# A change to a kernel

A Trainium2 kernel in Tile for eight cores. Each change is traced through the code before it is run; then its result is given, and at the end why.

## The inputs

From the reference program:

~~~python
D_MODEL = 1024
BATCH = 1
SEQ = 512
DEPTH = 2
HEAD_DIM = 64
N_SB_HEADS = 12
SB_WIDTH = N_SB_HEADS * HEAD_DIM
N_MEM_HEADS = 4
MEM_WIDTH = N_MEM_HEADS * HEAD_DIM
MEM_TOKENS = 256
MIX_WIDTH = SB_WIDTH + MEM_WIDTH
POOL_WINDOWS = (2, 4, 8, 16)
N_POOL_GROUPS = len(POOL_WINDOWS)
POOL_WIDTH = SB_WIDTH
POOL_GROUP = POOL_WIDTH // N_POOL_GROUPS
D_FF = -(-8 * D_MODEL // (3 * 256)) * 256
SB_BLOCK = 128
N_A_LAYERS = DEPTH // 2
N_B_LAYERS = DEPTH - N_A_LAYERS
EPS = 1e-6
kernel_name = "yoco_pool_stickbreak_hybrid"
_drawn_inputs = setup_float32
def setup_float32(seed: int = 0) -> dict:
    key = jax.random.key(0)
    ks = jax.random.split(key, 24)
    f32 = jnp.float32
    out_gain = (2.0 * DEPTH) ** -0.5
    def w(k, shape, fan_in, gain=1.0):
        return jax.random.normal(k, shape, f32) * (gain * fan_in ** -0.5)
    def g(k, shape):
        return 1.0 + 0.05 * jax.random.normal(k, shape, f32)
    na, nb = N_A_LAYERS, N_B_LAYERS
    return {
        "x": jax.random.normal(ks[0], (BATCH, SEQ, D_MODEL), f32),
        "mem": jax.random.normal(ks[1], (BATCH, MEM_TOKENS, D_MODEL), f32),
        "mem_norm": g(ks[2], (D_MODEL,)),
        "a_norm_mix": g(ks[3], (na, D_MODEL)),
        "a_w_in": w(ks[4], (na, D_MODEL, MIX_WIDTH), D_MODEL),
        "a_w_group": w(ks[5], (na, N_POOL_GROUPS, POOL_GROUP, POOL_GROUP), POOL_GROUP),
        "a_scale": g(ks[6], (na, POOL_WIDTH)),
        "a_w_mem_kv": w(ks[7], (na, D_MODEL, 2 * MEM_WIDTH), D_MODEL),
        "a_w_out": w(ks[8], (na, MIX_WIDTH, D_MODEL), MIX_WIDTH, out_gain),
        "a_norm_ffn": g(ks[9], (na, D_MODEL)),
        "a_w_gu": w(ks[10], (na, D_MODEL, 2 * D_FF), D_MODEL),
        "a_w_down": w(ks[11], (na, D_FF, D_MODEL), D_FF, out_gain),
        "kv_norm": g(ks[12], (D_MODEL,)),
        "w_kv": w(ks[13], (D_MODEL, 2 * SB_WIDTH), D_MODEL),
        "b_norm_mix": g(ks[14], (nb, D_MODEL)),
        "b_w_q": w(ks[15], (nb, D_MODEL, MIX_WIDTH), D_MODEL),
        "b_w_mem_kv": w(ks[16], (nb, D_MODEL, 2 * MEM_WIDTH), D_MODEL),
        "b_w_out": w(ks[17], (nb, MIX_WIDTH, D_MODEL), MIX_WIDTH, out_gain),
        "b_norm_ffn": g(ks[18], (nb, D_MODEL)),
        "b_w_gu": w(ks[19], (nb, D_MODEL, 2 * D_FF), D_MODEL),
        "b_w_down": w(ks[20], (nb, D_FF, D_MODEL), D_FF, out_gain),
        "final_norm": g(ks[21], (D_MODEL,)),
    }
def setup_float32(seed=0):
    import zlib
    import numpy as np
    out = dict(_drawn_inputs(seed))
    spreads = {}
    factors = {'mem_norm': 8.0,
     'a_norm_mix': 3.14,
     'a_scale': 2.838,
     'a_norm_ffn': 2.81,
     'kv_norm': 4.167,
     'b_norm_mix': 8.0,
     'b_norm_ffn': 3.206}
    for name, (base, spread) in spreads.items():
        noise = np.random.default_rng([zlib.crc32(name.encode()), seed]).standard_normal(out[name].shape)
        drawn = base * np.exp(spread * noise) if base else spread * noise
        out[name] = __import__('jax').numpy.asarray(drawn.astype(out[name].dtype))
    for name, factor in factors.items():
        out[name] = (out[name] * factor).astype(out[name].dtype)
    return out
def setup_inputs():
    return {k: jnp.asarray(v).astype(jnp.bfloat16) for k, v in setup_float32(0).items()}
~~~

## The kernel

This version passes the check below. Lines that stand in the diff are not repeated here, as marked.

~~~python
import numpy as np
import ml_dtypes
from concourse import mybir
import concourse.bass as bass
BF = mybir.dt.bfloat16
F32 = mybir.dt.float32
HF = mybir.dt.float16
ALU = mybir.AluOpType
ACT = mybir.ActivationFunctionType
AXL = mybir.AxisListType
ALL = [list(range(8))]
AX = ("core_a", "core_b", "hbm")
EPS = 1e-6
NEG = -30000.0
FT = (128, 128, 96)
def input_shard_spec():
    return {"a_w_down": (None, AX, None), "b_w_down": (None, AX, None)}
def _tables():
    bf = ml_dtypes.bfloat16
    common = np.zeros((128, 512), np.float32)
    i = np.arange(128)
    common[:, 0:128] = np.eye(128)
    common[:, 128:256] = -(i[:, None] > i[None, :]).astype(np.float32)
    common[:, 256:384] = -1.0
    common[:, 384:512] = 1.0
    band = np.zeros((8, 128, 400), np.float32)
    mask = np.zeros((8, 128, 16), np.float32)
    for c in range(8):
        g, half = c // 2, c % 2
        w = 2 ** (g + 1)
        t = np.arange(256)
        pos = t + 256 * half
        cnt = np.minimum(pos + 1, w)
        full = np.zeros((272, 256), np.float32)
        for tt in range(256):
            for d in range(w):
                src = tt - d
                if pos[tt] - d >= 0:
                    full[src + 16, tt] += 1.0 / cnt[tt]
            full[tt + 16, tt] -= 1.0
        band[c, :, 0:256] = full[16:144]
        band[c, :, 256:384] = full[144:272, 128:256]
        band[c, 0:16, 384:400] = full[0:16, 0:16]
        q = 16 * c + np.arange(16)
        mask[c] = np.where(i[:, None] < q[None, :], 0.0, NEG)
    return common.astype(bf), band.astype(bf), mask.astype(bf)
def kernel(tc, ins, outs):
    nc = tc.nc
    common_np, band_np, mask_np = _tables()
    common_d = nc.inline_tensor(common_np, name="tbl_common")
    band_d = nc.inline_tensor(band_np, name="tbl_band")
    mask_d = nc.inline_tensor(mask_np, name="tbl_mask")
    V, S, PE, G = nc.vector, nc.scalar, nc.tensor, nc.gpsimd
    def after(dma, inst):
        if inst is not None:
            tc.add_manual_dep(
                dma.ins,
                inst.ins.name,
                mybir.DependencyInfo(mybir.DependencyClass.Sync, mybir.DependencyReason.DATA),
                reason="hold a load back",
            )
    with (
# ... lines 63 to 70 stand in the diff
        pid = nc.sync.partition_id()
        grp = pid // 2
# ... lines 73 to 176 stand in the diff
            ps = psm.tile([128, 256], F32, name="sm")
            for k in range(8):
                PE.matmul(ps[:], mT[:, k, 128 * t : 128 * t + 128], wkvm[:, k].rearrange("p a b -> p (a b)"), start=k == 0, stop=k == 7)
            S.activation(kvs[:, t].rearrange("p a b -> p (a b)"), ps[:, 0:128], ACT.Copy, scale=rst[:, 2 + t : 3 + t])
            S.activation(mkvb[:, t, :], ps[:, 128:256], ACT.Copy, scale=rst[:, 2 + t : 3 + t])
        kTa = ap.tile([64, 256], HF, name="kTa")
        ps = psm.tile([64, 256], HF, name="sm")
# ... lines 184 to 226 stand in the diff
            sm = tp.tile([128, 1], F32, name="smx")
            rs = tp.tile([128, 1], F32, name="rsx")
            e = tp.tile([128, 256], F32, name="esm")
            pn = tp.tile([128, 256], HF, name="pn")
            V.tensor_reduce(mx[:], ps, axis=AXL.X, op=ALU.max)
            V.tensor_scalar(nb[:], mx[:], -scale, None, op0=ALU.mult)
            S.activation(e[:], ps, ACT.Exp, bias=nb[:], scale=scale, accum_out=sm[:])
            V.reciprocal(rs[:], sm[:])
            V.tensor_scalar(pn[:], e[:], rs[:], None, op0=ALU.mult)
            return pn
        for t in range(2):
            ps = psm.tile([128, 256], F32, name="sm")
            PE.matmul(ps[:], qT[:, 128 * t : 128 * t + 128], kTa[:], start=True, stop=True)
            pn = softmax_rows(ps[:], 0.125)
            pt = psm.tile([128, 2, 128], HF, name="sm")
            for j in range(2):
                PE.transpose(pt[:, j, :], pn[:, 128 * j : 128 * j + 128], id16[:])
            V.tensor_copy(prT[:, :, 128 * t : 128 * t + 128], pt[:])
# ... lines 245 to 257 stand in the diff
            ps = psm.tile([128, 32], F32, name="sm")
            for k in range(8):
                PE.matmul(ps[:], ones, sq[:, k, :], start=k == 0, stop=k == 7)
            r = tp.tile([128, 32], F32, name=f"r{s}")
            S.activation(r[:], ps[:], ACT.Ln, bias=eps[:], scale=1.0 / 1024)
            S.activation(r[:], r[:], ACT.Exp, scale=-0.5)
            res = []
            for j, g in enumerate(gs):
                xg = tp.tile([128, 8, 32], F32, name=f"xg{j}")
                V.tensor_tensor(xg[:], xT_[:], bc(gain[g], [128, 8, 32]), op=ALU.mult)
                h = tp.tile([128, 8, 32], dt, name=f"h{s}{j}{tag}", tag=f"h{s}{j}")
                V.tensor_tensor(h[:], xg[:], r.unsqueeze(1).to_broadcast([128, 8, 32]), op=ALU.mult)
                res.append(h)
            return res
        def proj(ps_out, w, kslice, rhs_of_k, nk=8):
            for k in range(nk):
                PE.matmul(ps_out, w[:, k, kslice], rhs_of_k(k), start=k == 0, stop=k == nk - 1)
        def gather_h(s, h, nm):
            dst = ap.tile([128, 8, 256], HF, name=f"hall{nm}{s}", tag=f"hall{s}")
            with tc.collective(replica_groups=ALL, shared_outs=[dst[:]], sems=1, stream=s) as cc:
                inc = cc.remote_dma_broadcast_einops(
                    dst[:], h.rearrange("p k t -> p (k t)"), remote_sem=cc.sems[0], repeat="R p f -> S p R f"
                )
                cc.wait_inc(cc.sems[0], inc, acquire=[dst[:]])
            return dst
        def ffn(s, nm, hall):
            actT = ap.tile([128, 3, 256], HF, name=f"actT{nm}{s}", tag=f"actT{s}")
# ... lines 285 to 291 stand in the diff
                            ps[0:sz, t, :], gu[nm][:, k, t, 128 * j : 128 * j + sz], hv[:, :, k, :], start=k == 0, stop=k == 7
                        )
                marks.append(mm)
                e = tp.tile([128, 256], F32, name="e")
                V.tensor_scalar(e[0:sz], ps[0:sz, 0, :], -40.0, None, op0=ALU.max)
                S.activation(e[0:sz], e[0:sz], ACT.Exp, scale=-1.0)
                S.activation(e[0:sz], e[0:sz], ACT.Ln, bias=1.0)
                S.activation(e[0:sz], e[0:sz], ACT.Exp, scale=-1.0)
                e1 = tp.tile([128, 256], F32, name="e1")
                V.tensor_tensor(e1[0:sz], e[0:sz], ps[0:sz, 0, :], op=ALU.mult)
# ... lines 302 to 308 stand in the diff
                            ps[:, mm_, :], wd[nm][0:sz, j, 128 * (m + mm_) : 128 * (m + mm_) + 128], actT[0:sz, j, :], start=j == 0, stop=j == 2
                        )
                o = dsend[:, :, m : m + 2, :].rearrange("p s m t -> p m s t")
                i = ps.rearrange("p m (s t) -> p m s t", s=8)
                if m % 4 == 0:
                    S.activation(o, i, ACT.Copy)
                else:
                    V.tensor_copy(o, i)
            drecv = ap.tile([128, 8, 256], HF, name=f"drecv{nm}{s}", tag=f"drecv{s}")
            with tc.collective(replica_groups=ALL, shared_outs=[drecv[:]], sems=1, stream=s) as cc:
                inc = cc.remote_dma_broadcast_einops(
                    drecv[:], dsend.rearrange("p s m t -> p s (m t)"), remote_sem=cc.sems[0], rearrange="R p S f -> S p R f"
                )
                cc.wait_inc(cc.sems[0], inc, acquire=[drecv[:]])
            return drecv, marks
        def fold(s, drecv, xprev, nm):
            ps = psm.tile([128, 8, 32], F32, name="sm")
            for r in range(8):
                PE.matmul(ps.rearrange("p a b -> p (a b)"), ident, drecv[:, r, :], start=r == 0, stop=r == 7)
            xn = ap.tile([128, 8, 32], F32, name=f"x{nm}{s}")
# ... lines 329 to 341 stand in the diff
        kTB = ap.tile([128, 2, 256], HF, name="kTB")
        mv = mkv_all.rearrange("p (g h) (t c) -> p g h t c", h=2, t=2)
        for pr in range(2):
            for t in range(2):
                kk = tp.tile([128, 2, 64], HF, name="kk")
                V.tensor_copy(kk[:], mv[:, 2 * pr : 2 * pr + 2, 0, t, 0:64])
                ps = psm.tile([128, 128], HF, name="sm")
                PE.transpose(ps[:], kk.rearrange("p a b -> p (a b)"), id16[:])
                V.tensor_copy(kTB[:, pr, 128 * t : 128 * t + 128], ps[:])
        vB = ap.tile([128, 2, 4, 64], HF, name="vB")
        for t in range(2):
            V.tensor_copy(vB[:, t], mv[:, :, 0, t, 64:128])
        mexp = ap.tile([128, 6, 2, 16], BF, name="mexp")
        V.tensor_copy(mexp.rearrange("p a b c -> p (a b) c"), mask.unsqueeze(1).to_broadcast([128, 12, 16]))
        qbd, qmb = [], []
        for s in range(2):
            t_ = ap.tile([128, 6, 2, 2, 16], HF, name=f"qbd{s}")
            V.memset(t_[:], 0.0)
            qbd.append(t_)
            t_ = ap.tile([128, 2, 2, 32], HF, name=f"qmb{s}")
            V.memset(t_[:], 0.0)
            qmb.append(t_)
# ... lines 364 to 370 stand in the diff
            dA.append(d)
            marks += mk
        for k in range(0, 8, 2):
            after(ld(out=wkv[:, k : k + 2, :], in_=kp(ins["w_kv"])[:, k : k + 2, :]), marks[0])
        for k in range(0, 8, 4):
# ... lines 376 to 382 stand in the diff
            x2.append(xn)
            hk, hq = norm(s, xn, ["kv_norm", "b_norm_mix"], "B")
            ps = psm.tile([128, 6, 32], F32, name="sm")
            for m in range(6):
                proj(ps[:, m, :], wkv, slice(128 * m, 128 * m + 128), lambda k: hk[:, k, :])
            ks = ap.tile([128, 16, 2, 6], HF, name=f"ks{s}")
            S.activation(ks.rearrange("p i b m -> p m b i"), ps.rearrange("p m (b i) -> p m b i", b=2), ACT.Copy)
            kall[s] = ap.tile([128, 8, 192], HF, name=f"kall{s}")
            with tc.collective(replica_groups=ALL, shared_outs=[kall[s][:]], sems=1, stream=s) as cc:
                inc = cc.remote_dma_broadcast_einops(
                    kall[s][:], ks.rearrange("p i b m -> p (i b m)"), remote_sem=cc.sems[0], repeat="R p f -> S p R f"
                )
                cc.wait_inc(cc.sems[0], inc, acquire=[kall[s][:]])
            ps = psm.tile([128, 6, 32], F32, name="sm")
            for m in range(6):
                proj(ps[:, m, :], wkv, slice(768 + 128 * m, 896 + 128 * m), lambda k: hk[:, k, :])
            vT = tp.tile([128, 6, 32], HF, name=f"vT{s}")
            S.activation(vT[:], ps[:], ACT.Copy)
            ps = psm.tile([32, 768], HF, name="sm")
            for m in range(6):
                PE.transpose(ps[:, 128 * m : 128 * m + 128], vT[:, m, :], id16[:])
            vs = ap.tile([32, 768], HF, name=f"vs{s}")
            V.tensor_copy(vs[:], ps[:])
            for b in range(2):
                vall[2 * s + b] = ap.tile([128, 768], HF, name=f"vall{2 * s + b}")
            with tc.collective(replica_groups=ALL, shared_outs=[vall[2 * s][:], vall[2 * s + 1][:]], sems=1, stream=s) as cc:
                inc = 0
                for b in range(2):
                    inc += cc.remote_dma_broadcast_einops(
                        vall[2 * s + b][:], vs[16 * b : 16 * b + 16, :], remote_sem=cc.sems[0], repeat="R p f -> S (R p) f"
                    )
                cc.wait_inc(cc.sems[0], inc, acquire=[vall[2 * s][:], vall[2 * s + 1][:]])
            ps = psm.tile([128, 8, 32], F32, name="sm")
            for m in range(8):
                proj(ps[:, m, :], wq, slice(128 * m, 128 * m + 128), lambda k: hq[:, k, :])
            for h in range(2):
                pp = slice(64 * h, 64 * h + 64)
                V.tensor_scalar(
                    qbd[s][pp, :, :, h, :], ps[pp, 0:6, :].rearrange("p m (b i) -> p m b i", b=2), 0.125, None, op0=ALU.mult
                )
                V.tensor_copy(qmb[s][pp, :, h, :], ps[pp, 6:8, :])
            oB = ap.tile([128, 8, 32], HF, name=f"oB{s}")
            ps = psm.tile([128, 256], F32, name="sm")
            for pr in range(2):
                PE.matmul(
                    ps[64 * pr : 64 * pr + 64, :], qmb[s][:, pr].rearrange("p a b -> p (a b)"), kTB[:, pr, :], start=True, stop=True
                )
            pn = softmax_rows(ps[:], 0.125)
            pt = psm.tile([128, 2, 128], HF, name="sm")
            for j in range(2):
                PE.transpose(pt[:, j, :], pn[:, 128 * j : 128 * j + 128], id16[:])
            pmT = tp.tile([128, 2, 128], HF, name=f"pmT{s}")
            V.tensor_copy(pmT[:], pt[:])
            ps = psm.tile([128, 2, 64], F32, name="sm")
            for pr in range(2):
                for j in range(2):
                    PE.matmul(
                        ps[:, pr, :], vB[:, j, 2 * pr : 2 * pr + 2, :].rearrange("p a b -> p (a b)"), pmT[:, j, 64 * pr : 64 * pr + 64],
                        start=j == 0, stop=j == 1,
                    )
            for h in range(2):
                pp = slice(64 * h, 64 * h + 64)
                V.tensor_copy(oB[pp, 6:8, :], ps[pp, :, 32 * h : 32 * h + 32])
            nkb = 2 * s + 2
            zs, sps, spbs, ws = [], [], [], []
# ... lines 448 to 454 stand in the diff
                        z[:, pr].rearrange("p a b -> p (a b)"),
                        kv4[:, :, kb % 2, pr],
                        qbd[s][:, pr, b0:2].rearrange("p a b c -> p (a b c)"),
                        start=pr == 0, stop=True, skip_group_check=True,
                    )
                if kb >= 2 * s:
                    PE.matmul(
                        z[:, :, 0, :], ident, mexp.rearrange("p a b c -> p a (b c)"), start=False, stop=True, skip_group_check=True
                    )
                zs.append(z)
                sp = tp.tile([128, 6, nb, 32], F32, name=f"sp{kb}", bufs=1)
                V.tensor_scalar(sp[:], z[:], 40.0, None, op0=ALU.min)
                S.activation(sp[:], sp[:], ACT.Exp)
                S.activation(sp[:], sp[:], ACT.Ln, bias=1.0)
                V.tensor_tensor(sp[:], sp[:], z[:], op=ALU.max)
                spb = tp.tile([128, 6, nb, 32], BF, name=f"spb{kb}", bufs=1)
                V.tensor_copy(spb[:], sp[:])
                sps.append(sp)
                spbs.append(spb)
            for kb in range(nkb):
                z = zs[kb]
                f2 = lambda a: a.rearrange("p a b c -> p (a b c)")
                PE.matmul(f2(z[:]), tri, f2(spbs[kb][:]), start=False, stop=True, skip_group_check=True)
                for k2 in range(kb + 1, nkb):
                    if k2 == nkb - 1:
                        PE.matmul(z[:, :, 1, :], nones, spbs[k2][:, :, 0, :], start=False, stop=True, skip_group_check=True)
                    else:
                        PE.matmul(f2(z[:]), nones, f2(spbs[k2][:]), start=False, stop=True, skip_group_check=True)
                V.tensor_tensor(sps[kb][:], z[:], sps[kb][:], op=ALU.subtract)
                w = tp.tile(list(z.shape), BF, name=f"w{kb}", bufs=1)
                S.activation(w[:], sps[kb][:], ACT.Exp)
                ws.append(w)
            ops = psm.tile([128, 6, 2, 32], F32, name="sm")
            for pr in range(6):
                for kb in range(nkb):
                    b0 = 1 if kb == nkb - 1 else 0
                    PE.matmul(
                        ops[:, pr, b0:2, :].rearrange("p a b -> p (a b)"),
                        vall[kb][:, 128 * pr : 128 * pr + 128],
                        ws[kb][:, pr].rearrange("p a b -> p (a b)"),
                        start=kb == 0, stop=kb == nkb - 1, skip_group_check=True,
                    )
            for h in range(2):
                pp = slice(64 * h, 64 * h + 64)
                V.tensor_copy(
                    oB[pp, 0:6, :].rearrange("p m (b i) -> p m b i", b=2), ops[pp, :, :, 16 * h : 16 * h + 16]
                )
            ps = psm.tile([128, 8, 32], F32, name="sm")
            for m in range(8):
                proj(ps[:, m, :], wob, slice(128 * m, 128 * m + 128), lambda k: oB[:, k, :])
            xn = ap.tile([128, 8, 32], F32, name=f"x3{s}")
            V.tensor_tensor(xn[:], ps[:], x2[s][:], op=ALU.add)
            x3.append(xn)
            (h,) = norm(s, xn, ["b_norm_ffn"], "C")
            hallB.append(gather_h(s, h, "B"))
        for s in range(2):
            d, _ = ffn(s, "b", hallB[s])
            dB.append(d)
        for s in range(2):
            xn = fold(s, dB[s], x3[s][:], "4")
            (y,) = norm(s, xn, ["final_norm"], "D", BF)
            ps = psm.tile([32, 1024], BF, name="sm")
            for k in range(8):
                PE.transpose(ps[:, 128 * k : 128 * k + 128], y[:, k, :], ident)
            yo = ap.tile([32, 1024], BF, name=f"yo{s}")
            V.tensor_copy(yo[:], ps[:])
            ya2 = ap.tile([128, 2, 1024], BF, name=f"ya{s}", tag=f"hall{s}")
            ya = [ya2[:, b, :] for b in range(2)]
            with tc.collective(replica_groups=ALL, shared_outs=[ya2[:]], sems=1, stream=s) as cc:
                inc = 0
                for b in range(2):
                    inc += cc.remote_dma_broadcast_einops(
                        ya[b], yo[16 * b : 16 * b + 16, :], remote_sem=cc.sems[0], repeat="R p f -> S (R p) f"
                    )
                cc.wait_inc(cc.sems[0], inc, acquire=[ya2[:]])
            for b in range(2):
                kb = 2 * s + b
                ld(out=outs[0][0, 128 * kb : 128 * kb + 128, :], in_=ya[b])
~~~

## The check

Each version is built for the chip and then run in the instruction-level simulator with its race detector on. The run must end, and the outputs must be finite and agree with the reference within bounds. A version can fail by a data race, a semaphore race, a deadlock, NaN or inf, wrong values, a read of memory that it has not written, or a refusal by the build. The simulator fills memory that was never written with NaN and refuses most reads of bytes that still belong to an earlier tile. Tile gives a tile its slot at its first write; tiles of one tag take their slots in the order in which the code first writes them, while other ready work may be reordered; a deadlock over slots is found when the kernel is built.

## Change 1, to the kernel above

~~~diff
--- before.py
+++ after.py
@@ -63,8 +63,7 @@
         tc.sbuf_pool(name="wts", bufs=1) as wp,
         tc.sbuf_pool(name="act", bufs=1) as ap,
         tc.sbuf_pool(name="tmp", bufs=2) as tp,
-        tc.psum_pool(name="pga", bufs=2) as pga,
-        tc.psum_pool(name="pz", bufs=4) as pz,
+        tc.psum_pool(name="pb", bufs=6) as pb,
         tc.psum_pool(name="psm", bufs=2) as psm,
     ):
         S.preload_act_table_set("natural_log_exp_and_others")
@@ -73,104 +72,114 @@
         half = pid % 2
         ld = nc.sync.dma_start
         com = wp.tile([128, 512], BF, name="com")
-        ld(out=com[:], in_=common_d[:, :])
         ident, tri = com[:, 0:128], com[:, 128:256]
         nones, ones = com[:, 256:384], com[:, 384:512]
         vt = wp.tile([64, 128], BF, name="vt")
         V.memset(vt[:], 0.0)
-        vecs = ["a_norm_mix", "mem_norm", "a_norm_ffn", "kv_norm", "b_norm_mix", "b_norm_ffn", "final_norm"]
+        vecs = ["a_norm_ffn", "kv_norm", "b_norm_mix", "b_norm_ffn", "final_norm"]
+        fgb = wp.tile([128, 16], BF, name="fgb")
         x = ins["x"][0]
         front = wp.tile([128, 8192], BF, name="front", tag="wq")
         xt = [front[:, 1024 * t : 1024 * t + 1024] for t in range(2)]
         mt = [front[:, 2048 + 1024 * t : 3072 + 1024 * t] for t in range(2)]
-        xe = wp.tile([80, 1024], BF, name="xe")
-        win = front[:, 4096:6144].rearrange("p (k n) -> p k n", k=8)
-        wkvm = front[:, 6144:8192].rearrange("p (k a n) -> p k a n", k=8, a=4)
+        wkvm = front[:, 4096:6144].rearrange("p (k a n) -> p k a n", k=8, a=4)
+        halo = front[0:16, 6144:7168]
+        xe = front[0:64, 7168:8192]
+        win = wp.tile([128, 8, 320], BF, name="win")
         wg = wp.tile([96, 2, 192], BF, name="wg")
         band = wp.tile([128, 400], BF, name="band")
         mask = wp.tile([128, 16], BF, name="mask")
-        woa = wp.tile([128, 8, 1024], BF, name="woa", tag="wo")
+        woa = wp.tile([128, 2, 1024], BF, name="woa")
         gu = {}
         wd = {}
+        pk = lambda w: w.rearrange("(p k) n -> p k n", k=8)
+        kp = lambda w: w.rearrange("(k p) n -> p k n", p=128)
+        row = lambda nm: ins[nm] if len(ins[nm].shape) == 1 else ins[nm][0]
         ld(out=xt[0], in_=x[bass.ds(half * 256, 128), :])
-        for n, nm in enumerate(vecs):
-            src = ins[nm] if len(ins[nm].shape) == 1 else ins[nm][0]
-            nc.scalar.dma_start(out=vt[8 * n : 8 * n + 8, :], in_=src.rearrange("(k p) -> k p", p=128))
-        ld(out=vt[56:57, :], in_=ins["a_scale"][:, bass.ds(grp * 192, 128)])
-        ld(out=vt[57:58, 0:64], in_=ins["a_scale"][:, bass.ds(grp * 192 + 128, 64)])
+        nc.scalar.dma_start(out=com[:], in_=common_d[:, :])
+        for n, nm in enumerate(("a_norm_mix", "mem_norm")):
+            nc.scalar.dma_start(out=fgb[:, 8 * n : 8 * n + 8], in_=row(nm).rearrange("(p k) -> p k", k=8))
         ld(out=xt[1], in_=x[bass.ds(half * 256 + 128, 128), :])
-        for t in range(2):
-            ld(out=mt[t], in_=ins["mem"][0, 128 * t : 128 * t + 128, :])
+        ld(out=halo, in_=x[bass.ds(half * 240, 16), :])
+        ld(out=win[:, :, 64:320], in_=pk(ins["a_w_in"][0])[:, :, bass.ds(grp * 192, 256)])
+        ld(out=win[:, :, 0:64], in_=pk(ins["a_w_in"][0])[:, :, bass.ds(grp * 64 + 768, 64)])
+        for t in range(2):
+            nc.scalar.dma_start(out=mt[t], in_=ins["mem"][0, 128 * t : 128 * t + 128, :])
+        for nm, o in (("a", 0), ("b", 2)):
+            src = pk(ins[f"{nm}_w_mem_kv"][0])
+            for j in range(2):
+                ld(out=wkvm[:, :, o + j, :], in_=src[:, :, bass.ds(grp * 64 + 256 * j, 64)])
+        ld(out=band[:], in_=band_d[bass.ds(pid, 1), :, :].rearrange("o p n -> (o p) n"))
+        ld(out=wg[:], in_=ins["a_w_group"][0, bass.ds(grp, 1), :, :].rearrange("o (t p) n -> p (o t) n", p=96))
+        ld(out=vt[40:41, :], in_=ins["a_scale"][:, bass.ds(grp * 192, 128)])
+        ld(out=vt[41:42, 0:64], in_=ins["a_scale"][:, bass.ds(grp * 192 + 128, 64)])
+        wo_src = ins["a_w_out"][0]
+        ld(out=woa[:, 0, :], in_=wo_src[bass.ds(grp * 192, 128), :])
+        ld(out=woa[0:64, 1, :], in_=wo_src[bass.ds(grp * 192 + 128, 64), :])
+        ld(out=woa[64:128, 1, :], in_=wo_src[bass.ds(grp * 64 + 768, 64), :])
         for kb in range(4):
             ld(out=xe[16 * kb : 16 * kb + 16, :], in_=x[bass.ds(pid * 16 + 128 * kb, 16), :])
-        ld(out=xe[64:80, :], in_=x[bass.ds(half * 240, 16), :])
-        kp = lambda w: w.rearrange("(k p) n -> p k n", p=128)
-        for nm, o in (("a", 0), ("b", 2)):
-            src = kp(ins[f"{nm}_w_mem_kv"][0])
-            for j in range(2):
-                ld(out=wkvm[:, :, o + j, :], in_=src[:, :, bass.ds(grp * 64 + 256 * j, 64)])
-        ld(out=win[:, :, 0:192], in_=kp(ins["a_w_in"][0])[:, :, bass.ds(grp * 192, 192)])
-        ld(out=win[:, :, 192:256], in_=kp(ins["a_w_in"][0])[:, :, bass.ds(grp * 64 + 768, 64)])
-        ld(out=band[:], in_=band_d[bass.ds(pid, 1), :, :].rearrange("o p n -> (o p) n"))
-        ld(out=wg[:], in_=ins["a_w_group"][0, bass.ds(grp, 1), :, :].rearrange("o (t p) n -> p (o t) n", p=96))
+        for n, nm in enumerate(vecs):
+            ld(out=vt[8 * n : 8 * n + 8, :], in_=row(nm).rearrange("(k p) -> k p", p=128))
         ld(out=mask[:], in_=mask_d[bass.ds(pid, 1), :, :].rearrange("o p n -> (o p) n"))
-        wo_src = ins["a_w_out"][0]
-        poolrows = wo_src[0:768, :].rearrange("(g r) n -> r g n", r=192)
-        woa_v = woa.rearrange("p (g t) n -> p g t n", t=2)
-        ld(out=woa_v[:, :, 0, :], in_=poolrows[0:128])
-        ld(out=woa_v[0:64, :, 1, :], in_=poolrows[128:192])
-        ld(out=woa_v[64:128, :, 1, :], in_=wo_src[768:1024, :].rearrange("(g r) n -> r g n", r=64))
-        def load_ffn(nm, dep=None):
+        def load_ffn(nm, dep=None, dep2=None):
             gu[nm] = wp.tile([128, 8, 2, 352], BF, name=f"gu{nm}")
             wd[nm] = wp.tile([128, 3, 1024], BF, name=f"wd{nm}")
             src = ins[f"{nm}_w_gu"][0].rearrange("(k p) (t n) -> p k t n", p=128, t=2)
-            for k in range(0, 8, 2):
-                for kk in (k, k + 1):
-                    after(ld(out=gu[nm][:, kk], in_=src[:, kk, :, bass.ds(pid * 352, 352)]), dep)
+            for k in range(8):
+                after(ld(out=gu[nm][:, k], in_=src[:, k, :, bass.ds(pid * 352, 352)]), dep if k < 4 else dep2)
             ds = ins[f"{nm}_w_down"][0]
-            after(ld(out=wd[nm][:, 0:2, :], in_=ds[0:256, :].rearrange("(j p) n -> p j n", p=128)), dep)
-            after(ld(out=wd[nm][0:96, 2, :], in_=ds[256:352, :]), dep)
+            after(ld(out=wd[nm][:, 0:2, :], in_=ds[0:256, :].rearrange("(j p) n -> p j n", p=128)), dep2)
+            after(ld(out=wd[nm][0:96, 2, :], in_=ds[256:352, :]), dep2)
         load_ffn("a")
         id16 = wp.tile([128, 128], HF, name="id16")
-        V.tensor_copy(id16[:], ident)
+        G.tensor_copy(id16[:], ident)
         eps = wp.tile([128, 1], F32, name="eps")
         V.memset(eps[:], EPS)
-        vps = psm.tile([128, 64], BF, name="sm")
-        PE.transpose(vps[:], vt[:], ident[0:64, 0:64])
-        gains = wp.tile([128, 64], F32, name="gains")
-        V.tensor_copy(gains[:], vps[:])
-        gain = {n: gains[:, 8 * j : 8 * j + 8] for j, n in enumerate(vecs)}
+        fg = wp.tile([128, 16], F32, name="fg")
+        V.tensor_copy(fg[:], fgb[:])
         bc = lambda a, shape: a.unsqueeze(len(a.shape)).to_broadcast(shape)
         stat = ap.tile([128, 5], F32, name="stat")
         rst = ap.tile([128, 5], F32, name="rst")
         xT = ap.tile([128, 8, 256], HF, name="xT", tag="drecv0")
         mT = ap.tile([128, 8, 256], HF, name="mT", tag="drecv1")
         hT = ap.tile([128, 8, 16], HF, name="hT")
-        xoT = ap.tile([128, 8, 64], F32, name="xoT")
         def rms_rows(src, rows, col):
             junk = tp.tile([128, 1024], BF, name="junk", bufs=1)
             S.activation(junk[0:rows], src, ACT.Square, accum_out=stat[0:rows, col : col + 1])
             S.activation(rst[0:rows, col : col + 1], stat[0:rows, col : col + 1], ACT.Ln, bias=eps[0:rows], scale=1.0 / 1024)
             S.activation(rst[0:rows, col : col + 1], rst[0:rows, col : col + 1], ACT.Exp, scale=-0.5)
         def flip(src, rows):
-            ps = pz.tile([128, 8, rows], BF, name="z")
-            for k in range(8):
-                PE.transpose(ps[:, k, :], src[:, 128 * k : 128 * k + 128], ident[0:rows, 0:rows])
+            ps = pb.tile([128, 8, rows], BF, name="big")
+            sv = src.rearrange("p (j k) -> p k j", k=8)
+            for k in range(8):
+                PE.transpose(ps[:, k, :], sv[:, k, :], ident[0:rows, 0:rows])
             return ps
         for t in range(2):
             ps = flip(xt[t], 128)
-            V.tensor_tensor(xT[:, :, 128 * t : 128 * t + 128], ps[:], bc(gain["a_norm_mix"], [128, 8, 128]), op=ALU.mult)
+            V.tensor_tensor(xT[:, :, 128 * t : 128 * t + 128], ps[:], bc(fg[:, 0:8], [128, 8, 128]), op=ALU.mult)
             rms_rows(xt[t], 128, t)
+        ps = flip(halo, 16)
+        V.tensor_tensor(hT[:], ps[:], bc(fg[:, 0:8], [128, 8, 16]), op=ALU.mult)
+        rms_rows(halo, 16, 4)
+        u = []
+        for t, (src, rows) in enumerate(((xT[:, :, 0:128], 128), (xT[:, :, 128:256], 128), (hT[:], 16))):
+            ps = pb.tile([rows, 256], F32, name="big")
+            for k in range(8):
+                PE.matmul(ps[:], src[:, k, :], win[:, k, 0:256], start=k == 0, stop=k == 7)
+            ut = ap.tile([rows, 256], HF, name=f"u{t}")
+            col = t if t < 2 else 4
+            S.activation(ut[:], ps[:], ACT.Copy, scale=rst[0:rows, col : col + 1])
+            u.append(ut)
         for t in range(2):
             ps = flip(mt[t], 128)
-            V.tensor_tensor(mT[:, :, 128 * t : 128 * t + 128], ps[:], bc(gain["mem_norm"], [128, 8, 128]), op=ALU.mult)
+            V.tensor_tensor(mT[:, :, 128 * t : 128 * t + 128], ps[:], bc(fg[:, 8:16], [128, 8, 128]), op=ALU.mult)
             rms_rows(mt[t], 128, 2 + t)
-        ps = flip(xe, 80)
-        V.tensor_tensor(hT[:], ps[:, :, 64:80], bc(gain["a_norm_mix"], [128, 8, 16]), op=ALU.mult)
-        S.activation(xoT[:], ps[:, :, 0:64], ACT.Copy)
-        halo = ap.tile([16, 1024], BF, name="halo")
-        ld(out=halo[:], in_=x[bass.ds(half * 240, 16), :])
-        rms_rows(halo[:], 16, 4)
+        qT = ap.tile([64, 256], HF, name="qT")
+        ps = psm.tile([64, 256], HF, name="sm")
+        for t in range(2):
+            PE.transpose(ps[:, 128 * t : 128 * t + 128], u[t][:, 0:64], id16[:])
+        V.tensor_copy(qT[:], ps[:])
         kvs = ap.tile([128, 2, 2, 64], HF, name="kvs")
         mkvb = ap.tile([128, 2, 128], HF, name="mkvb")
         for t in range(2):
@@ -184,43 +193,10 @@
         for t in range(2):
             PE.transpose(ps[:, 128 * t : 128 * t + 128], kvs[:, t, 0, :], id16[:])
         V.tensor_copy(kTa[:], ps[:])
-        mkv_all = ap.tile([128, 8, 256], HF, name="mkv_all")
-        with tc.collective(replica_groups=ALL, shared_outs=[mkv_all[:]], sems=1, stream="M") as cc:
-            inc = cc.remote_dma_broadcast_einops(
-                mkv_all[:], mkvb.rearrange("p a b -> p (a b)"), remote_sem=cc.sems[0], repeat="R p f -> S p R f"
-            )
-            cc.wait_inc(cc.sems[0], inc, acquire=[mkv_all[:]])
-        u = []
-        for t, (src, rows) in enumerate(((xT[:, :, 0:128], 128), (xT[:, :, 128:256], 128), (hT[:], 16))):
-            ps = psm.tile([rows, 256], F32, name="sm")
-            for k in range(8):
-                PE.matmul(ps[:], src[:, k, :], win[:, k, :], start=k == 0, stop=k == 7)
-            ut = ap.tile([rows, 256], HF, name=f"u{t}")
-            col = t if t < 2 else 4
-            S.activation(ut[:], ps[:], ACT.Copy, scale=rst[0:rows, col : col + 1])
-            u.append(ut)
-        qT = ap.tile([64, 256], HF, name="qT")
-        ps = psm.tile([64, 256], HF, name="sm")
-        for t in range(2):
-            PE.transpose(ps[:, 128 * t : 128 * t + 128], u[t][:, 192:256], id16[:])
-        V.tensor_copy(qT[:], ps[:])
-        send = ap.tile([128, 8, 2, 32], HF, name="sendA")
-        pT = ap.tile([96, 2, 256], HF, name="pooledT")
-        for c in range(2):
-            sl = slice(96 * c, 96 * c + 96)
-            ps = psm.tile([96, 256], F32, name="sm")
-            PE.matmul(ps[:], u[0][:, sl], band[:, 0:256], start=True, stop=False)
-            PE.matmul(ps[:, 128:256], u[1][:, sl], band[:, 256:384], start=False, stop=False)
-            PE.matmul(ps[:, 0:16], u[2][:, sl], band[0:16, 384:400], start=False, stop=True)
-            V.tensor_copy(pT[:, c, :], ps[:])
-        sview = lambda t: send[:, :, t, :].rearrange("p s (b i) -> p s b i", b=2)
+        slab = ap.tile([128, 2, 256], HF, name="slab")
+        prT = ap.tile([128, 2, 256], HF, name="prT")
+        sview = lambda a: a.rearrange("p (s b i) -> p s b i", b=2, s=8)
         pview = lambda a: a.rearrange("p (b s i) -> p s b i", b=2, s=8)
-        for t, (d0, dn) in enumerate(((0, 128), (128, 64))):
-            ps = psm.tile([dn, 256], F32, name="sm")
-            for c in range(2):
-                PE.matmul(ps[:], wg[:, c, d0 : d0 + dn], pT[:, c, :], start=c == 0, stop=c == 1)
-            V.tensor_scalar(sview(t)[0:dn], pview(ps[:]), gains[0:dn, 56 + t : 57 + t], None, op0=ALU.mult)
-        prT = ap.tile([128, 2, 256], HF, name="prT")
         def softmax_rows(ps, scale):
             mx = tp.tile([128, 1], F32, name="mx")
             nb = tp.tile([128, 1], F32, name="nb")
@@ -245,13 +221,52 @@
         ps = psm.tile([128, 256], F32, name="sm")
         for j in range(2):
             PE.matmul(ps[64:128, :], kvs[:, j, 1, :], prT[:, j, :], start=j == 0, stop=j == 1)
-        V.tensor_copy(sview(1)[64:128], pview(ps[64:128, :]))
-        oA = ap.tile([128, 8, 64], HF, name="oA")
-        with tc.collective(replica_groups=ALL, shared_outs=[oA[:]], sems=1, stream="M") as cc:
+        V.tensor_copy(sview(slab[64:128, 1]), pview(ps[64:128, :]))
+        vps = psm.tile([128, 64], BF, name="sm")
+        PE.transpose(vps[:], vt[:], ident[0:64, 0:64])
+        gains = wp.tile([128, 64], F32, name="gains")
+        V.tensor_copy(gains[:], vps[:])
+        gain = {n: gains[:, 8 * j : 8 * j + 8] for j, n in enumerate(vecs)}
+        pT = ap.tile([96, 2, 256], HF, name="pooledT")
+        for c in range(2):
+            sl = slice(64 + 96 * c, 160 + 96 * c)
+            ps = pb.tile([96, 256], F32, name="big")
+            PE.matmul(ps[:], u[0][:, sl], band[:, 0:256], start=True, stop=False)
+            PE.matmul(ps[:, 128:256], u[1][:, sl], band[:, 256:384], start=False, stop=False)
+            PE.matmul(ps[:, 0:16], u[2][:, sl], band[0:16, 384:400], start=False, stop=True)
+            V.tensor_copy(pT[:, c, :], ps[:])
+        for t, (d0, dn) in enumerate(((0, 128), (128, 64))):
+            ps = pb.tile([dn, 256], F32, name="big")
+            for c in range(2):
+                PE.matmul(ps[:], wg[:, c, d0 : d0 + dn], pT[:, c, :], start=c == 0, stop=c == 1)
+            V.tensor_scalar(sview(slab[0:dn, t]), pview(ps[:]), gains[0:dn, 40 + t : 41 + t], None, op0=ALU.mult)
+        xsend = ap.tile([128, 8, 8, 32], HF, name="xsend", tag="dsend0")
+        pss = [pb.tile([128, 2, 256], F32, name="big") for _ in range(4)]
+        for t in range(2):
+            for m in range(8):
+                PE.matmul(
+                    pss[m // 2][:, m % 2, :], woa[:, t, 128 * m : 128 * m + 128], slab[:, t, :],
+                    start=t == 0 and m % 2 == 0, stop=t == 1, skip_group_check=True,
+                )
+        for m in range(0, 8, 2):
+            o = xsend[:, :, m : m + 2, :].rearrange("p s m t -> p m s t")
+            i = pss[m // 2].rearrange("p m (s t) -> p m s t", s=8)
+            if m % 4 == 0:
+                S.activation(o, i, ACT.Copy)
+            else:
+                V.tensor_copy(o, i)
+        xrecv = ap.tile([128, 8, 256], HF, name="xrecv")
+        with tc.collective(replica_groups=ALL, shared_outs=[xrecv[:]], sems=1, stream="M") as cc:
             inc = cc.remote_dma_broadcast_einops(
-                oA[:], send.rearrange("p s t j -> p s (t j)"), remote_sem=cc.sems[0], rearrange="R p S f -> S p R f"
+                xrecv[:], xsend.rearrange("p s m t -> p s (m t)"), remote_sem=cc.sems[0], rearrange="R p S f -> S p R f"
             )
-            cc.wait_inc(cc.sems[0], inc, acquire=[oA[:]])
+            cc.wait_inc(cc.sems[0], inc, acquire=[xrecv[:]])
+        mkv_all = ap.tile([128, 8, 256], HF, name="mkv_all")
+        with tc.collective(replica_groups=ALL, shared_outs=[mkv_all[:]], sems=1, stream="M") as cc:
+            inc = cc.remote_dma_broadcast_einops(
+                mkv_all[:], mkvb.rearrange("p a b -> p (a b)"), remote_sem=cc.sems[0], repeat="R p f -> S p R f"
+            )
+            cc.wait_inc(cc.sems[0], inc, acquire=[mkv_all[:]])
         def norm(s, xT_, gs, tag, dt=HF):
             sq = tp.tile([128, 8, 32], BF, name="sq")
             S.activation(sq[:], xT_[:], ACT.Square)
@@ -285,7 +300,7 @@
             hv = hall.rearrange("p r (k t) -> p r k t", k=8)
             marks = []
             for j, sz in enumerate(FT):
-                ps = pga.tile([128, 2, 256], F32, name="ga")
+                ps = pb.tile([128, 2, 256], F32, name="big")
                 for t in range(2):
                     for k in range(8):
                         mm = PE.matmul(
@@ -302,7 +317,7 @@
                 V.tensor_tensor(actT[0:sz, j, :], e1[0:sz], ps[0:sz, 1, :], op=ALU.mult)
             dsend = ap.tile([128, 8, 8, 32], HF, name=f"dsend{nm}{s}", tag=f"dsend{s}")
             for m in range(0, 8, 2):
-                ps = pga.tile([128, 2, 256], F32, name="ga")
+                ps = pb.tile([128, 2, 256], F32, name="big")
                 for mm_ in range(2):
                     for j, sz in enumerate(FT):
                         PE.matmul(
@@ -329,13 +344,19 @@
             V.tensor_tensor(xn[:], ps[:], xprev, op=ALU.add)
             return xn
         x1, hallA = [], []
-        oAv = oA.rearrange("p r (t j) -> p r t j", t=2)
         for s in range(2):
             ps = psm.tile([128, 8, 32], F32, name="sm")
-            for m in range(8):
-                proj(ps[:, m, :], woa, slice(128 * m, 128 * m + 128), lambda k: oAv[:, 2 * (k // 2) + s, k % 2, :])
+            for n in range(4):
+                PE.matmul(
+                    ps.rearrange("p a b -> p (a b)"), ident, xrecv[:, 2 * n + s, :], start=n == 0, stop=False, skip_group_check=True
+                )
+            own = slice(32 * s, 32 * s + 32)
+            for k in range(8):
+                PE.matmul(
+                    ps[:, k, :], xe[own, 128 * k : 128 * k + 128], ident[own, own], start=False, stop=k == 7, skip_group_check=True
+                )
             xn = ap.tile([128, 8, 32], F32, name=f"x1{s}")
-            V.tensor_tensor(xn[:], ps[:], xoT[:, :, 32 * s : 32 * s + 32], op=ALU.add)
+            V.tensor_copy(xn[:], ps[:])
             x1.append(xn)
             (h,) = norm(s, xn, ["a_norm_ffn"], "A")
             hallA.append(gather_h(s, h, "A"))
@@ -364,7 +385,7 @@
         kall, vall = {}, {}
         wkv = wp.tile([128, 8, 1536], BF, name="wkv")
         wq = wp.tile([128, 8, 1024], BF, name="wq", tag="wq")
-        wob = wp.tile([128, 8, 1024], BF, name="wob", tag="wo")
+        wob = wp.tile([128, 8, 1024], BF, name="wob")
         dA, marks = [], []
         for s in range(2):
             d, mk = ffn(s, "a", hallA[s])
@@ -376,7 +397,7 @@
             after(ld(out=wq[:, k : k + 4, :], in_=kp(ins["b_w_q"][0])[:, k : k + 4, :]), marks[1])
         for k in range(0, 8, 4):
             after(ld(out=wob[:, k : k + 4, :], in_=kp(ins["b_w_out"][0])[:, k : k + 4, :]), marks[3])
-        load_ffn("b", marks[4])
+        load_ffn("b", marks[4], marks[4])
         hallB, x2, x3, dB = [], [], [], []
         for s in range(2):
             xn = fold(s, dA[s], x1[s][:], "2")
@@ -448,7 +469,7 @@
             for kb in range(nkb):
                 b0 = 1 if kb == nkb - 1 else 0
                 nb = 2 - b0
-                z = pz.tile([128, 6, nb, 32], F32, name="z")
+                z = pb.tile([128, 6, nb, 32], F32, name="big")
                 kv4 = kall[kb // 2].rearrange("p r (i b m) -> p (r i) b m", m=6, b=2)
                 for pr in range(6):
                     PE.matmul(
~~~

### Trace

1. The hunks in the diff's order.
 - Pools: `pga` (2) and `pz` (4) become `pb` (6); `psm` keeps 2.
 - Loads: `front` now holds `wkvm`, `halo`, `xe`; `win` becomes its own [128,8,320]; `woa` shrinks to [128,2,1024] with no tag; `fgb`/`fg` are added; several loads move to the scalar queue; `vt` has five vectors; `id16` is made on GpSimd.
 - `flip` uses strided columns, and the projections move ahead of the memory part.
 - The `mkv_all` collective moves; `send`, `oA`, `xoT` go; `slab`, `xsend` (tag `dsend0`), `pss`, `xrecv` arrive.
 - `ffn` and `z` take tag `big`.
 - `x1` is a sum over `xrecv` plus a transpose of `xe`.
 - `wob` loses tag `wo`; `load_ffn` takes a second dependency.

2. PSUM. The largest tiles are `[128, 8, 128]` BF, 2048 B, and `[128, 2, 256]` F32, 2048 B: one bank each. 6 + 2 = 8 banks. `pss` holds four of six; for s=1 four `z` tiles live together, while the other matmul outputs of that stretch use `psm`. The held `pss` tiles are read by copies that need no further `big` slot, and the four `z` tiles fit in the six, so no cycle over slots forms.

3. Does the new feature order agree? `sv[:, k, :]` picks columns 8j+k, so partition j holds feature 8j+k. `fgb` is `"(p k) -> p k"`, and `win` and `wkvm` use `pk`, also row 8p+k. For k=0, 3, 7 and p=127 the rows are 1016, 1019, 1023 on every side. Agreement.

4. `win` columns: 64:320 take 256 columns from grp*192; at grp=3 that is 576:832, inside 1024. 0:64 takes the memory queries. Matmuls read 0:256, `qT` reads u 0:64, and the pooled slices are 64:160 and 160:256. The extra 64 columns are not read. The two writes do not overlap.

5. Gains: five vectors fill `vt` rows 0:40, a_scale rows 40 and 41, and the read is `gains[0:dn, 40 + t : 41 + t]`. For t=1 only 64 partitions are read. `norm` is given only names that remain in `vecs`. `vt` is zeroed first, so the transpose reads no unwritten byte.

6. Operands: `G.tensor_copy(id16[:], ident)` is SBUF to SBUF, so the Trainium skill's bar of GpSimd from PSUM does not touch it. Scalar-queue loads use static offsets, so they need no `pid` value from the sync engine.

7. `pss` accumulation. For t=0, m=0 has start and clears the bits of the whole bank; m=1 has no start and overwrites columns 256:512; at t=1 both halves add. The Trainium skill's PSUM page gives exactly this rule: bits cleared for the bank, overwriting where clear. m=6 and 7 behave alike in the fourth bank.

8. Who fills `slab`? [0:128,0] and [0:64,1] come from the pooled loop, [64:128,1] from attention. `woa` has rows grp*192+0:128, then 128:192, then 768+64*grp: matching rows. All are written before the matmuls.

9. Receiver: the slab column is s*32+b*16+i, so slot S carries the 32 tokens of core S. Sender 2n+s has half s, which covers blocks 2s and 2s+1; `xe[own]` for s=1 has rows 32:64, blocks 2 and 3. The first `xrecv` matmul starts over all 256 columns and the other three add. Each `xe` matmul then adds a 128 by 32 transpose.

10. Do the K=32 matmuls at partition 32 collide with K=128 ones in one bank? The full matmul uses every row group, including the one the small tile needs, and within one s all small tiles share a row group. The s=1 tile can take a slot only after its reader. Closed by these row groups.

11. `xe` now lives in `front`, whose tag `wq` is retaken by `wq`. The last `xe` read is in the `x1` loop; the `wq` loads come later in the code and wait for the release of `front`. `xsend` shares `dsend0` with `dsenda0`, whose first write likewise comes after the send.

12. Does SBUF space hold? Several tiles were unshared, so the total is added in bytes per partition. Weights pool:
 - `com` 1024, `vt` 256, `fgb` 32, `front`/`wq` 16384, `win` 5120, `wg` 768, `band` 800, `mask` 32, `woa` 4096: 28512.
 - `gu` 2×11264 and `wd` 2×6144: 34816.
 - `id16`, `eps`, `fg`, `gains`: 580. `wkv` 24576, `wob` 16384.
 Sum 104868.

13. Activation pool:
 - stats 64, `drecv` 8192, `hT` 256, `u` 1536, `qT`/`kTa`/`kvs`/`mkvb` 2048, `slab`/`prT`/`pooledT` 3072: 15168.
 - `dsend` 8192, `xrecv` 4096, `mkv_all` 4096, `hall` 8192, `actT` 3072: 27648.
 - x1 to x4 8192, `kTB` and `vB` 2048, `mexp` 384, `qbd` 1536, `qmb` 512, `ks` 768, `vs` 3072, `kall` 6144, `vall` 6144, `oB` 1024, `yo` 4096: 33920.
 Sum 76736.

14. Temporary pool, two slots unless `bufs=1`: four scalars 256, `esm` 2048, `pn` 1024, `junk` 2048, `sq` 1024, `r` 512, `xg` 4096, four `h` tags 4096, `e` and `e1` 4096, `kk` 512, `vT` 1536, `pmT` 2048, `sp` 5376, `spb` 2688, `w` 2688. Sum 34048.

15. Total: 104868 + 76736 + 34048 = 215652 B. The Trainium skill's SBUF page gives 224 KiB active less 16 KiB of descriptor scratch, about 208 KiB = 212992 B. The new version is 2660 B above. Check against the passing code: remove `win` 5120, `woa` 4096, `xrecv` 4096, `slab` 1024, `fgb`/`fg` 96; add back `xe` 2048, `halo` 2048, `xoT` 2048, `oA` 1024, `send` 1024. That is 209412 B, which fits by 3580; the growth of 6240 exceeds that room. Padding only adds.

16. Weighing: data flow, bank use, index maps and tag reuse close in steps 2 to 11. The one open finding is the space total, which is met at build before anything runs. The page's figure is approximate, so a somewhat larger real limit would let the version pass. The forecast is a refusal by the build for lack of SBUF space.

Verdict before the run: the build refuses it (chance of passing: 40 in 100).

### Result

The version was refused by the build.

~~~text
ValueError: Not enough space for pool "tmp" with 33.25 kb per partition, max_allocated=0 in MemoryType.SB. There was 30.46875 kb per partition left
Pool allocated at kernel.py:74
~~~

## Trying a fix

Step 15 found this fault. The message's 33.25 kb for `tmp` is step 14's 34048 B; 30.46875 kb left leaves 2848 B missing, close to step 15's 2660 before padding. At least that much must be shared; `woa` is dead before `wob` loads, and their lost tag costs 4096 B.

~~~diff
--- before.py
+++ after.py
@@ -90,5 +90,5 @@
         band = wp.tile([128, 400], BF, name="band")
         mask = wp.tile([128, 16], BF, name="mask")
-        woa = wp.tile([128, 2, 1024], BF, name="woa")
+        woa = wp.tile([128, 2, 1024], BF, name="woa", tag="wo")
         gu = {}
         wd = {}
@@ -386,5 +386,5 @@
         wkv = wp.tile([128, 8, 1536], BF, name="wkv")
         wq = wp.tile([128, 8, 1024], BF, name="wq", tag="wq")
-        wob = wp.tile([128, 8, 1024], BF, name="wob")
+        wob = wp.tile([128, 8, 1024], BF, name="wob", tag="wo")
         dA, marks = [], []
         for s in range(2):
~~~

The shared slot takes the 16384 B of `wob`, so 4096 B come free: 34.46875 kb against 33.25 kb, a margin of 1248 B. `woa` is written first and last read by the `pss` matmuls; the `wob` loads stand later and already wait for `marks[3]`, so no cycle over slots arises. The remaining risk is a fault in the new data flow that the refusal hid, above all in the `xe` matmuls or the collectives. Chance of passing: 83 in 100.

The patched version passed the check.

The run confirms that sharing one slot gives back enough space, and the data flow passes behind the refusal; the patched version was not run on a chip. The patch cures the fault and adds no order that matters: the `wob` loads already wait for `marks[3]`, which follows the `woa` matmuls through `xrecv`. It gives up only the separate slots. `win` could have shared the slot of tag `wo` instead of `woa`.

## Why change 1 failed

Tiles of one tag share slots sized to the largest of them, by the tool's description, and a pool reserves each tag's slots as long as it is open, here for the whole kernel. Before the change `win` was a slice of `front`, and `woa` shared tag `wo` with `wob`, so neither cost anything beyond what the later weights took. That sharing kept the passing kernel inside the space, with 3392 B to spare: the growth of 6240 B less the shortage.

On a chip. The build refuses this version, so no program exists and nothing reaches a chip.

The trace in hindsight. The forecast was right, for the real cause. Steps 12 to 15 decided it, and their sum for `tmp` and their growth both hold.

The trace's overflow lies 188 B below the shortage in the message. That is partly padding (`eps` would take 32 B instead of 4 B), and the rest is not settled by the printed lines.

The result settles the doubt in step 16, that a larger real limit might let the version pass. The patched version keeps the data flow of steps 3 to 10, so its pass supports those closures in the simulator. The chance of passing below even was earned by the sum; that it was no lower than 40 came from a limit that the page gives only as approximate.

To carry over. When a change moves a tile out of a shared region or drops a `tag`, add its full bytes to the pool total, and compare the growth with the room the passing kernel had left.
